# A change to a kernel

A Trainium2 kernel in raw Bass. Each change is traced through the code before it is run; then its result is given, and at the end why.

## The inputs

From the reference program:

~~~python
D_MODEL = 1024
BATCH = 1
SEQ = 1024
DEPTH = 1
N_MIXERS = 3
PLE_DIM = 256
EPS = 1e-6
ATTN_HEADS = 16
ATTN_KV_HEADS = 4
ATTN_HEAD_DIM = 64
WINDOW = 128
ATTN_BLOCK = 128
CONV_WIDTH = 31
SSM_EXPAND = 2
SSM_D_INNER = SSM_EXPAND * D_MODEL
SSM_HEAD_DIM = 64
SSM_HEADS = SSM_D_INNER // SSM_HEAD_DIM
SSM_GROUPS = 8
SSM_STATE = 128
SSM_CONV = 4
SSM_CHUNK = 128
MLP_HIDDEN = 4 * D_MODEL
kernel_name = "hybrid_swa_conformer_ssd_trunk"
~~~

The reference program's inputs, by name, type and shape:

~~~text
x: float32 [1, 1024, 1024]
p: float32 [1, 1, 1024, 256]
mix_norm_g: float32 [1, 1024]
mlp_norm_g: float32 [1, 1024]
ple_norm_g: float32 [1, 1024]
a_wqkv: float32 [1, 1024, 1536]
a_q_norm_g: float32 [1, 64]
a_k_norm_g: float32 [1, 64]
a_sinks: float32 [1, 16]
a_wo: float32 [1, 1024, 1024]
b_w_pw1: float32 [0, 1024, 2048]
b_b_pw1: float32 [0, 2048]
b_w_dw: float32 [0, 31, 1024]
b_b_dw: float32 [0, 1024]
b_ln_g: float32 [0, 1024]
b_ln_b: float32 [0, 1024]
b_w_pw2: float32 [0, 1024, 1024]
b_b_pw2: float32 [0, 1024]
c_w_in: float32 [0, 1024, 6176]
c_w_conv: float32 [0, 4, 4096]
c_b_conv: float32 [0, 4096]
c_dt_bias: float32 [0, 32]
c_A_log: float32 [0, 32]
c_D: float32 [0, 32]
c_norm_g: float32 [0, 2048]
c_w_out: float32 [0, 2048, 1024]
m_w1: float32 [1, 1024, 4096]
m_w2: float32 [1, 4096, 1024]
ple_w_proj: float32 [1, 256, 1024]
ple_w_gate: float32 [1, 1024, 1024]
~~~

## The kernel

This version passes the check below. Parts that the changes do not touch are left out, as marked.

~~~python
from contextlib import ExitStack
import concourse.bass as bass
from concourse import mybir
F32 = mybir.dt.float32
F32R = mybir.dt.float32r
ALU = mybir.AluOpType
ACT = mybir.ActivationFunctionType
AX = mybir.AxisListType
P = 128
BANK = 512
EPS = 1e-6
HI, LO = 0, 1
# ... lines 13 to 19 stand in the diff
    H = sinks.shape[0]
    QKV = wqkv.shape[1]
    KV = (QKV // HD - H) // 2
    G = H // KV
    NB = T // P
    KT = D // P
    NG = w1.shape[1] // BANK
    MT = BANK // P
    PT = p.shape[1] // P
    NC = D // BANK
    GROUPS = KV
    assert (KT, NB, G, KV, HD, NG, PT, NC) == (8, 8, 4, 4, 64, 8, 2, 2)
# ... lines 32 to 43 left out
    with ExitStack() as ctx:
        def sem(name):
            return ctx.enter_context(nc.semaphore(name))
        def sb(name, shape, dt, where=ctx):
            return where.enter_context(nc.sbuf_tensor(name, shape, dt))
# ... lines 49 to 56 left out
        ident = sb("ident", [P, P], F32)
        gq_col = sb("gq_col", [P, 1], F32)
        gq_s = sb("gq_s", [P, 1], F32)
        gk_col = sb("gk_col", [P, 1], F32)
        sink = sb("sink", [P, H], F32)
        nsink = sb("nsink", [P, H], F32)
        half = sb("half", [P, 8], F32)
        warm = sb("warm", [P, 1], F32)
# ... lines 65 to 79 stand in the diff
        xT = sb("xT", [P, 2, KT, P], F32R, in_a)
        kn = sb("kn", [P, 2 * KV * HD], F32, in_a)
        qn = sb("qn", [P, H * HD], F32, in_a)
        qT = sb("qT", [P, H, P], F32R, in_a)
# ... lines 84 to 90 stand in the diff
        xn = sb("xn", [P, D], F32, in_a)
        xb = sb("xb", [P, D], F32, in_a)
        in_a.close()
        in_b = ExitStack()
        uT = sb("uT", [P, 2, KT, T], F32R, in_b)
        hn = sb("hn", [P, D], F32, in_b)
        only_b = ExitStack()
        xr = sb("xr", [P, D], F32, only_b)
        oT = sb("oT", [P, 2, 2, BANK], F32R, only_b)
        only_b.close()
        emb = sb("emb", [P, NB, PT * P], F32, in_b)
# ... lines 102 to 109 stand in the diff
        w1_s = WB[:].rearrange("p (s k n) -> p s k n", s=2, k=KT)
        w2_s = WA[:, 0:8192].rearrange("p (s k n) -> p s k n", s=2, k=MT)
        hid = WA[:, 8192:16384].rearrange("p (s k n) -> p s k n", s=2, k=MT)
        g1_s = WA[:, 0:8192].rearrange("p (s k n) -> p s k n", s=2, k=KT)
# ... lines 114 to 124 stand in the diff
        raw_in = [sem(f"raw_in{i}") for i in range(8)]
        ring_in = [sem(f"ring_in{i}") for i in range(2)]
# ... lines 127 to 142 left out
        x_squared = sem("x_squared")
        x_var = sem("x_var")
        x_rstd = sem("x_rstd")
# ... lines 146 to 148 left out
        xT_ready = sem("xT_ready")
        projected = {X: sem(f"{X}_projected") for X in PARTS}
        squared = {X: sem(f"{X}_squared") for X in PARTS}
        summed = {X: sem(f"{X}_summed") for X in PARTS}
        var_ready = {X: sem(f"{X}_var_ready") for X in PARTS}
        rstd_ready = {X: sem(f"{X}_rstd_ready") for X in PARTS}
        normed = {X: sem(f"{X}_normed") for X in PARTS}
        turned = {X: sem(f"{X}_turned") for X in PARTS}
        T_hi = {X: sem(f"{X}_T_hi") for X in PARTS}
        T_ready = {X: sem(f"{X}_T_ready") for X in PARTS}
        k_shifted = sem("k_shifted")
        v_staged = sem("v_staged")
        v_shifted = sem("v_shifted")
        v_hi = sem("v_hi")
        v_ready = sem("v_ready")
# ... lines 164 to 172 stand in the diff
        pT_hi = sem("pT_hi")
        pT_ready = sem("pT_ready")
# ... lines 175 to 205 left out
        def stand(eng, s, value):
            eng.wait_ge(s, value)
            if not isinstance(value, int):
                eng.sem_inc(passed, 1)
        def wait(eng, s, value):
            if not isinstance(value, int) or value > 0:
                eng.wait_ge(s, value)
        def split_to(kind, k, s):
            return {"kv": lambda: wq_kv[:, s, 2 * k:2 * k + 2, :],
                    "q0": lambda: wq_q[:, s, 2 * k:2 * k + 2, 0:BANK],
                    "q8": lambda: wq_q[:, s, 2 * k:2 * k + 2, BANK:D],
# ... lines 217 to 219 left out
                    "proj": lambda: wp_s[:, s, k, :]}[kind]()
        def shaped(raw, like):
# ... lines 222 to 227 stand in the diff
            return (ps[2], ps[3]) if odd else (ps[0], ps[1])
        @block.sync
        def _(sp):
            sp.dma_start(xb[:], x[0:P, :]).then_inc(x_in, 16)
            sp.dma_start(gain[:], mix_g.partition_broadcast(P)).then_inc(gain_in, 16)
# ... lines 233 to 239 stand in the diff
                sp.wait_ge(xn_ready, b)
# ... lines 241 to 247 stand in the diff
                sp.wait_ge(h_added, 2 * b)
                sp.dma_start(xr[:], x[bass.ds(b * P, P), :]).then_inc(xr_in, 16)
            for k in range(4):
                if k >= 2:
                    sp.wait_ge(w_split, U_W1 + k - 1)
                else:
                    sp.wait_ge(w_split, U_W1)
                sp.dma_start(ring[:, k % 2, :].rearrange("p (k n) -> p k n", k=2),
                             rows_of(w1, k, 0, BANK)).then_inc(ring_in[k % 2], 16)
                if k == 1:
                    sp.wait_ge(biased, H * NB)
                    sp.dma_start(xr[:], x[0:P, :]).then_inc(xr_in, 16)
# ... lines 260 to 292 left out
        def _(pool):
# ... lines 294 to 299 left out
            def row_norm(squares, var_sem, rstd_sem, b):
                stand(pool, squares, b + 1)
                pool.tensor_scalar(row_var[:], row_ssq[:], 1.0 / D, EPS, ALU.mult, ALU.add).then_inc(var_sem, 1)
                pool.wait_ge(var_sem, b + 1)
                pool.tensor_tensor(row_rstd[:], row_var[:], half[:, 0:1], ALU.pow).then_inc(rstd_sem, 1)
            def head_norm(X, b):
                stand(pool, summed[X], b + 1)
                pool.tensor_scalar(var[X][:], ssq[X][:], 1.0 / HD, EPS, ALU.mult, ALU.add).then_inc(var_ready[X], 1)
                pool.wait_ge(var_ready[X], b + 1)
                pool.tensor_tensor(rstd[X][:], var[X][:], half[:, 0:NH[X]], ALU.pow).then_inc(rstd_ready[X], 1)
# ... lines 310 to 321 left out
            def bias_of(h, cols, ready):
                slope = 2.0 ** (-8.0 * (h + 1) / H)
                pool.tensor_scalar(bias[:, h, cols], dist[:, cols], -slope, 1.0, ALU.mult, ALU.mult).then_inc(ready, 1)
            pool.memset(bias[:, :, 0:P], MASKED).then_inc(bias_first, 1)
# ... lines 326 to 333 stand in the diff
                stand(pool, scores_ready, 8 * b)
                copy(kT[:, :, :, 0, :].rearrange("p s v n -> p (s v) n"),
                     kT[:, :, :, 1, :].rearrange("p s v n -> p (s v) n")).then_inc(k_shifted, 1)
# ... lines 337 to 351 stand in the diff
                    shift_k(1)
# ... lines 353 to 363 stand in the diff
            body(NB - 1, last=True)
            for k in range(1, KT, 2):
                pool.wait_ge(wo_hi, k + 1)
                pool.tensor_tensor(wo_s[:, LO, k, :], wo_raw[:, k, :], wo_s[:, HI, k, :].bitcast(F32),
                                   ALU.subtract).then_inc(wo_odd, 1)
            with pool.Fori(0, 2 * NB) as b:
                row_norm(h_squared, h_var, h_rstd, b)
        @block.scalar
        def _(act):
            def hi_unit(u, kind, k, free=()):
                for s, v in free:
                    wait(act, s, v)
                if isinstance(u, int) and u < U_W1:
                    act.wait_ge(raw_in[u % 8], 16 * (u // 8 + 1))
                    raw = RES[:, u % 8, :]
                else:
                    act.wait_ge(ring_in[k % 2], (u - (U_W1 + k % 2)) * 8 + 16)
                    raw = ring[:, k % 2, :]
                dst = split_to(kind, k, HI)
                nc.scalar.activation(dst, shaped(raw, dst), ACT.Copy).then_inc(w_hi, 1)
            def wo_hi_unit(k):
                act.wait_ge(projected["q8"], NB)
                act.wait_ge(wo_in[k], 16)
                nc.scalar.activation(wo_s[:, HI, k, :], wo_raw[:, k, :], ACT.Copy).then_inc(wo_hi, 1)
            def x_squares(b):
                act.wait_ge(x_in, 16 * (b + 1))
                wait(act, xT_done, 2 * b)
                nc.scalar.activation(xn[:], xb[:], ACT.Square, accum_out=row_ssq[:]).then_inc(x_squared, 1)
            def xT_hi_half(b, hf):
                act.wait_ge(xT_done, 2 * b + (1 + hf))
                wait(act, projected["q8"], b)
                nc.scalar.activation(xT[:, HI, 4 * hf:4 * hf + 4, :], tr_bank[hf][:].rearrange("p (k n) -> p k n", k=4),
# ... lines 396 to 411 stand in the diff
                return vz[:, slot, s, HD:(2 * KV + 1) * HD].rearrange("p (v a d) -> p v a d", v=KV, a=2)[:, :, 0, :]
            def v_hi_part(b):
                act.wait_ge(v_staged, b + 1)
                if isinstance(b, int) and b == 0:
                    act.wait_ge(zeros_ready, 2)
                wait(act, v_shifted, b)
# ... lines 418 to 444 stand in the diff
                    wait(act, pv_done, t)
                    nc.scalar.activation(pT[:, HI, kt, :], pT_bank[kt][:], ACT.Copy).then_inc(pT_hi, 1)
            def attention_out(n, j):
# ... lines 448 to 451 left out
                nc.scalar.activation(dst, pv_bank[:, 0:2 * P], ACT.Copy).then_inc(attended, 1)
            def before(n, j, lag):
                return (n, j - lag) if j >= lag else (n - 1, j - lag + GROUPS)
            def body(n, first=False, last=False, x_too=True):
                for j in range(GROUPS):
                    t = 4 * n + j
                    if j == 0:
                        part_squares("q8", n)
# ... lines 460 to 478 stand in the diff
                        v_hi_part(n)
                    if not (first and j < 1):
                        pT_hi_part(t - 1)
                    if j == 1 and x_too:
# ... lines 483 to 492 left out
            def oT_hi_half(b, hf):
# ... lines 494 to 498 left out
                wait(act, wo_half, 2 * b + (hf - 1))
                src = RES[:].rearrange("p b n -> p (b n)")[:, bass.ds(b * D + hf * BANK, BANK)]
                nc.scalar.activation(oT[:, hf, HI, :], src, ACT.Copy).then_inc(oT_hi, 1)
            for col, g in ((gq_col, gq), (gk_col, gk)):
                for a in range(2):
                    act.dma_start(col[a * HD:(a + 1) * HD, :], g.rearrange("(d a) -> d a", a=1)).then_inc(consts_in, 16)
            act.dma_start(sink[:], sinks.partition_broadcast(P)).then_inc(consts_in, 16)
            act.wait_ge(half_ready, 1)
# ... lines 507 to 526 stand in the diff
            body(NB - 2, x_too=False)
            body(NB - 1, last=True, x_too=False)
# ... lines 529 to 531 left out
            def h_squares(b, summed_sem, base, bb):
                act.wait_ge(attended, NB * GROUPS)
                wait(act, uT_done, 2 * bb)
                stand(act, summed_sem, base + 2 * b + 2)
                src = RES[:].rearrange("p b n -> p (b n)")[:, bass.ds(b * D, D)]
                nc.scalar.activation(hn[:], src, ACT.Square, accum_out=row_ssq[:]).then_inc(h_squared, 1)
# ... lines 538 to 618 left out
        def _(dve):
            def lo_unit(u, kind, k):
                raw = RES[:, u % 8, :] if isinstance(u, int) and u < U_W1 else ring[:, k % 2, :]
                dst, top = split_to(kind, k, LO), split_to(kind, k, HI)
                dve.wait_ge(w_hi, u + 1)
                nc.vector.tensor_tensor(dst, shaped(raw, dst), top.bitcast(F32), ALU.subtract).then_inc(w_split, 1)
            def x_norm(b):
                dve.wait_ge(x_rstd, b + 1)
                nc.vector.scalar_tensor_tensor(out=xn[:], in0=xb[:], scalar=row_rstd[:], in1=gain[:],
                                               op0=ALU.mult, op1=ALU.mult).then_inc(xn_ready, 1)
            def xT_lo_half(b, hf):
                dve.wait_ge(xT_hi, 2 * b + (1 + hf))
                nc.vector.tensor_tensor(xT[:, LO, 4 * hf:4 * hf + 4, :], tr_bank[hf][:].rearrange("p (k n) -> p k n", k=4),
                                        xT[:, HI, 4 * hf:4 * hf + 4, :].bitcast(F32),
                                        ALU.subtract).then_inc(xT_ready, 1)
# ... lines 634 to 647 stand in the diff
                    proj_bank[X][:, 0:cols].rearrange("p (h d) -> p h d", d=HD).unsqueeze(2)
                    .to_broadcast([P, NH[X], 2, HD]),
# ... lines 650 to 668 stand in the diff
                dve.wait_ge(v_hi, b + 1)
                nc.vector.tensor_tensor(values(LO), vnext[:].rearrange("p (v d) -> p v d", v=KV),
                                        values(HI).bitcast(F32), ALU.subtract).then_inc(v_ready, 1)
            def add_bias(n, j, first):
                t, i = 4 * n + j, j % 2
                for r in range(G):
                    if r == 0:
                        if first:
                            dve.wait_ge(bias_first, 1 + H)
                        else:
                            dve.wait_ge(bias_full, G * (j + 1))
                        wait(dve, probs_turned, 2 * t - 2)
# ... lines 681 to 703 stand in the diff
                    dve.wait_ge(pT_hi, 2 * t + (1 + kt))
                    nc.vector.tensor_tensor(pT[:, LO, kt, :], pT_bank[kt][:], pT[:, HI, kt, :].bitcast(F32),
                                            ALU.subtract).then_inc(pT_ready, 1)
# ... lines 707 to 739 stand in the diff
                    if last and j == 1:
# ... lines 741 to 746 left out
            def wo_even_unit(k):
                dve.wait_ge(wo_hi, k + 1)
                nc.vector.tensor_tensor(wo_s[:, LO, k, :], wo_raw[:, k, :], wo_s[:, HI, k, :].bitcast(F32),
                                        ALU.subtract).then_inc(wo_even, 1)
            def oT_lo_half(b, hf):
                dve.wait_ge(oT_hi, 2 * b + (hf + 1))
                nc.vector.tensor_tensor(oT[:, hf, LO, :], flat[:, bass.ds(b * D + hf * BANK, BANK)],
                                        oT[:, hf, HI, :].bitcast(F32), ALU.subtract).then_inc(oT_ready, 1)
            dve.wait_ge(consts_in, 16 * 5)
            nc.vector.tensor_scalar(nsink[:], sink[:], -1.0, None, ALU.mult)
            nc.vector.tensor_scalar(gq_s[:], gq_col[:], HD ** -0.5, None, ALU.mult).then_inc(scales_ready, 1)
# ... lines 758 to 778 stand in the diff
            body(NB - 2, x_too=False)
            body(NB - 1, last=True, x_too=False)
            pT_lo_part(NB * GROUPS - 1)
            def add_attention(b, odd):
# ... lines 783 to 785 left out
                for c in range(NC):
                    nc.vector.tensor_tensor(flat[:, bass.ds(b * D + c * BANK, BANK)], ps[2 * odd + c][:],
                                            xr[:, c * BANK:(c + 1) * BANK], ALU.add).then_inc(h_added, 1)
# ... lines 789 to 825 left out
            def hid_lo_part(g, i):
                cols = slice((i // MT) * BANK, (i // MT + 1) * BANK)
# ... lines 828 to 830 left out
            def add_group(g, b, c):
                dve.wait_ge(w2_done, 16 * g + (2 * b + c + 1))
                wait(dve, h_summed, 16 * g + (2 * b + c - 15))
                cols = slice(c * BANK, (c + 1) * BANK)
# ... lines 835 to 860 left out
            def add_gated(s):
                c, b = s // NB, s % NB
                cols = slice(c * BANK, (c + 1) * BANK)
# ... lines 864 to 871 left out
            for q in range(4):
                cols = slice((q % 2) * BANK, (q % 2 + 1) * BANK)
                dve.wait_ge(eT_hi, q + 1)
                nc.vector.tensor_tensor(eT[:, LO, q // 2, cols], ps[q][:], eT[:, HI, q // 2, cols].bitcast(F32),
                                        ALU.subtract).then_inc(eT_ready, 1)
            for k in range(PT):
                lo_unit(U_PROJ + k, "proj", k)
            add_gated(0)
            add_gated(1)
            for s in range(2, NB * NC):
                if s < 6:
                    lo_unit(U_GATE1 + s - 2, "gate1", s - 2)
                add_gated(s)
        @block.tensor
        def _(pe):
# ... lines 887 to 892 stand in the diff
                        kt = 4 * hf + k
                        mm = nc.tensor.transpose(tr_bank[hf][:, k * P:(k + 1) * P], xn[:, kt * P:(kt + 1) * P], ident[:])
# ... lines 895 to 908 stand in the diff
                    for i, (s, m) in enumerate(PASSES):
                        mm = nc.tensor.matmul(proj_bank[X][:], xT[:, s, kt, :], w[:, m, kt, at:at + BANK],
                                              start=(kt == 0 and i == 0), stop=(kt == KT - 1 and i == 2))
# ... lines 912 to 944 stand in the diff
                    for m in (HI, LO):
                        mm = nc.tensor.matmul(dst, qT[:, G * j + r, :], kT[:, m, j, :, :].rearrange("p a n -> p (a n)"),
                                              start=(m == HI), stop=(m == LO))
                    if r % 2 == 1:
                        mm.then_inc(scores_ready, 1)
            def turn_probs(n, j):
                t = 4 * n + j
                pe.wait_ge(probs_ready, t + 1)
                wait(pe, pT_ready, 2 * t)
                for kt in range(2):
                    for r in range(G):
                        mm = nc.tensor.transpose(pT_bank[kt][:, pos(r) * P:(pos(r) + 1) * P],
                                                 probs[:, j % 2, r, kt * P:(kt + 1) * P], ident[:])
                    mm.then_inc(probs_turned, 1)
            def weigh_values(n, j):
# ... lines 960 to 962 left out
                wait(pe, attended, t)
                done = 0
                for kt in range(2):
                    for s, m in PASSES:
                        for odd in range(2):
                            at = 2 * HD * j + (0 if odd else HD)
                            mm = nc.tensor.matmul(pv_bank[:, 0:2 * P], vz[:, kt, s, at:at + 2 * HD],
# ... lines 970 to 972 left out
                mm.then_inc(pv_done, 1)
            def before(n, j, lag):
# ... lines 975 to 995 stand in the diff
                        weigh_values(*before(n, j, 2))
                    if not (first and j < 1):
# ... lines 998 to 1004 stand in the diff
                        pe.wait_ge(biased, H * NB)
                wait(pe, h_added, 2 * b - 2)
                for hf in range(2):
                    pe.wait_ge(oT_ready, 2 * b + (hf + 1))
                    for k in range(4):
                        for c in range(NC):
                            for i, (s, m) in enumerate(PASSES):
                                mm = nc.tensor.matmul(ps[2 * odd + c][:], oT[:, hf, s, k * P:(k + 1) * P],
                                                      wo_s[:, m, 4 * hf + k, c * BANK:(c + 1) * BANK],
                                                      start=(hf == 0 and k == 0 and i == 0),
# ... lines 1015 to 1025 stand in the diff
            body(NB - 1, last=True)
            project_out(1, True)
# ... lines 1028 to 1030 left out
            def turn_h(b, bb, banks):
                pe.wait_ge(hn_ready, bb + 1)
                if isinstance(bb, int) and bb < 2:
                    pe.wait_ge(pT_ready, 2 * NB * GROUPS)
                    pe.wait_ge(attended, NB * GROUPS)
                wait(pe, uT_ready, 2 * bb - 2)
                for hf in range(2):
                    for k in range(4):
                        kt = 4 * hf + k
                        mm = nc.tensor.transpose(banks[hf][:, k * P:(k + 1) * P], hn[:, kt * P:(kt + 1) * P], ident[:])
# ... lines 1041 to 1049 left out
            def group(g, first=False, last=False):
                for i in range(2 * MT):
# ... lines 1052 to 1060 left out
                    for kt in range(KT):
                        for q, (s, r) in enumerate(PASSES):
                            mm = nc.tensor.matmul(ps[i % 4][:], w1_s[:, s, kt, m * P:(m + 1) * P],
# ... lines 1064 to 1070 left out
                for b in range(NB):
# ... lines 1072 to 1076 left out
                    for c in range(NC):
                        a = 2 * b + c
                        wait(pe, h_summed, 16 * g + (a - 3))
                        for k in range(MT):
                            for q, (s, r) in enumerate(PASSES):
                                mm = nc.tensor.matmul(ps[4 + a % 4][:], hid[:, s, k, b * P:(b + 1) * P],
# ... lines 1083 to 1091 left out
            def gate(s):
# ... lines 1093 to 1102 left out
                for kt in range(KT):
                    for q, (u, m) in enumerate(PASSES):
                        mm = nc.tensor.matmul(ps[4 + s % 2][:], uT[:, u, kt, b * P:(b + 1) * P], w[:, m, kt, :],
                                              start=(kt == 0 and q == 0), stop=(kt == KT - 1 and q == 2))
                mm.then_inc(gate_done, 1)
            def embed(s):
# ... lines 1109 to 1113 left out
                for k in range(PT):
                    for q, (u, m) in enumerate(PASSES):
                        mm = nc.tensor.matmul(ps[6 + s % 2][:], eT[:, u, k, b * P:(b + 1) * P],
# ... lines 1117 to 1124 left out
            for q in range(4):
                for i in range(4):
                    b = (q % 2) * 4 + i
                    mm = nc.tensor.transpose(ps[q][:, i * P:(i + 1) * P], emb[:, b, (q // 2) * P:(q // 2 + 1) * P],
# ... lines 1129 to 1155 left out
~~~

## The check

Each version is built for the chip and then run in the instruction-level simulator with its race detector on. The run must end, and the outputs must be finite and agree with the reference within bounds. A version can fail by a data race, a semaphore race, a deadlock, NaN or inf, wrong values, a read of memory that it has not written, or a refusal by the build. The simulator fills memory that was never written with NaN and refuses most reads of bytes that still belong to an earlier tile.

## Change 1, to the kernel above

~~~diff
--- before.py
+++ after.py
@@ -13,7 +13,7 @@
 PASSES = ((HI, HI), (HI, LO), (LO, HI))
 MASKED = -1e30
 Q8_HEAD, Q8_TAIL = range(0, 6), range(6, 8)
-PARTS = ("kv", "q0", "q8")
+PARTS = ("q0", "k", "q8")
 def trunk_layer(nc, x, p, mix_g, mlp_g, ple_g, wqkv, gq, gk, sinks, wo, w1, w2, w_proj, w_gate, out):
     T, D = x.shape
     HD = gq.shape[0]
@@ -65,15 +65,12 @@
         row_ssq = sb("row_ssq", [P, 1], F32)
         row_var = sb("row_var", [P, 1], F32)
         row_rstd = sb("row_rstd", [P, 1], F32)
-        NH = {"kv": KV, "q0": H // 2, "q8": H // 2}
+        NH = {"k": KV, "q0": H // 2, "q8": H // 2}
         ssq = {X: sb(f"{X}_ssq", [P, NH[X]], F32) for X in PARTS}
         var = {X: sb(f"{X}_var", [P, NH[X]], F32) for X in PARTS}
         rstd = {X: sb(f"{X}_rstd", [P, NH[X]], F32) for X in PARTS}
         nmax = sb("nmax", [P, 2, G], F32)
         rmax = sb("rmax", [P, 2, G], F32)
-        dsink = sb("dsink", [P, 2, G], F32)
-        esink = sb("esink", [P, 2, G], F32)
-        esum = sb("esum", [P, 2, G], F32)
         denom = sb("denom", [P, 2, G], F32)
         rden = sb("rden", [P, 2, G], F32)
         in_a = ExitStack()
@@ -84,7 +81,7 @@
         kT = sb("kT", [P, 2, KV, 2, P], F32R, in_a)
         vnext = sb("vnext", [P, KV * HD], F32, in_a)
         vz = sb("vz", [P, 2, 2, (2 * KV + 1) * HD], F32R, in_a)
-        probs = sb("probs", [P, 2, G, 2 * P], F32, in_a)
+        probs = sb("probs", [P, 2, G, 2 * P + 1], F32, in_a)
         pT = sb("pT", [P, 2, 2, BANK], F32R, in_a)
         bias = sb("bias", [P, H, 2 * P], F32, in_a)
         dist = sb("dist", [P, 2 * P], F32, in_a)
@@ -102,8 +99,7 @@
         act_buf = sb("act_buf", [P, 2, BANK], F32, in_b)
         in_b.close()
         sig = act_buf
-        heads = {"kv": kn, "q0": qn, "q8": qn}
-        squares = {"kv": kn, "q0": qn, "q8": kn}
+        heads = {"k": kn, "q0": qn, "q8": qn}
         wq_q = WA[:].rearrange("p (s k n) -> p s k n", s=2, k=KT)
         wq_kv = WB[:].rearrange("p (s k n) -> p s k n", s=2, k=KT)
         wo_s = WA[:].rearrange("p (s k n) -> p s k n", s=2, k=KT)
@@ -114,11 +110,11 @@
         wp_s = WA[:, 8192:12288].rearrange("p (s k n) -> p s k n", s=2, k=PT)
         eT = WA[:, 12288:16384].rearrange("p (s k n) -> p s k n", s=2, k=PT)
         ps = [ctx.enter_context(nc.psum_tensor(f"bank{i}", [P, BANK], F32)) for i in range(8)]
-        proj_bank = {"kv": ps[0], "q0": ps[1], "q8": ps[0]}
+        pv_bank = ps[7]
+        proj_bank = {"k": ps[0], "q0": ps[1], "q8": ps[0]}
         score_bank = (ps[2], ps[3])
         pT_bank = (ps[4], ps[5])
         tr_bank = (ps[6], ps[1])
-        pv_bank = ps[7]
         consts_in = sem("consts_in")
         gain_in = sem("gain_in")
         x_in = sem("x_in")
@@ -164,9 +160,8 @@
         scores_ready = sem("scores_ready")
         biased = sem("biased")
         nmax_ready = sem("nmax_ready")
-        dsink_ready = sem("dsink_ready")
+        sink_placed = sem("sink_placed")
         exps_done = sem("exps_done")
-        denom_ready = sem("denom_ready")
         rden_ready = sem("rden_ready")
         probs_ready = sem("probs_ready")
         probs_turned = sem("probs_turned")
@@ -222,6 +217,8 @@
             return raw if len(like.shape) == 2 else raw.rearrange("p (k n) -> p k n", k=like.shape[1])
         def pos(r):
             return (r % 2) * 2 + r // 2
+        def turn_bank(X, hf):
+            return ps[1] if X == "q0" and hf == 1 else ps[6]
         def b_banks(odd):
             return (ps[6], ps[7]) if odd else (ps[4], ps[5])
         def d_banks(odd):
@@ -233,7 +230,7 @@
             for u in range(U_W1):
                 if u >= 8:
                     sp.wait_ge(w_split, u - 8 + 1)
-                col = (2 * BANK, 0, BANK)[u // 4]
+                col = (0, 2 * BANK, BANK)[u // 4]
                 sp.dma_start(RES[:, u % 8, :].rearrange("p (k n) -> p k n", k=2),
                              rows_of(wqkv, u % 4, col, BANK)).then_inc(raw_in[u % 8], 16)
             with sp.Fori(1, NB) as b:
@@ -241,7 +238,7 @@
                 sp.dma_start(xb[:], x[bass.ds(b * P, P), :]).then_inc(x_in, 16)
             sp.wait_ge(xn_ready, NB)
             sp.dma_start(gain[:], mlp_g.partition_broadcast(P)).then_inc(gain_in, 16)
-            sp.wait_ge(projected["kv"], NB)
+            sp.wait_ge(projected["k"], NB)
             for k in range(KT):
                 sp.dma_start(wo_raw[:, k, :], wo[k * P:(k + 1) * P, :]).then_inc(wo_in[k], 16)
             def load_residual(b):
@@ -326,8 +323,8 @@
             for h in range(H):
                 bias_of(h, slice(P, 2 * P), bias_first)
             row_norm(x_squared, x_var, x_rstd, 1)
-            head_norm("kv", 0)
             head_norm("q0", 0)
+            head_norm("k", 0)
             def copy(to, what):
                 return pool.tensor_scalar(to, what.bitcast(F32), 1.0, 1.0, ALU.mult, ALU.mult)
             def shift_k(b):
@@ -337,15 +334,29 @@
             def shift_v(b):
                 stand(pool, pv_done, 4 * b)
                 copy(vz[:, 0], vz[:, 1]).then_inc(v_shifted, 1)
+            def place_sinks(n, j):
+                t, i = 4 * n + j, j % 2
+                if not isinstance(t, int) or t >= 2:
+                    stand(pool, exps_done, t - 1)
+                pool.tensor_scalar(probs[:, i, :, 2 * P], sink[:, G * j:G * j + G], 1.0, 1.0, ALU.mult,
+                                   ALU.mult).then_inc(sink_placed, 1)
             def body(n, x_too=True, last=False):
                 head_norm("q8", n)
+                place_sinks(n, 1)
+                place_sinks(n, 2)
+                if not last:
+                    head_norm("q0", n + 1)
                 shift_v(n)
+                if x_too and not last:
+                    row_norm(x_squared, x_var, x_rstd, n + 2)
+                place_sinks(n, 3)
                 if not last:
-                    head_norm("kv", n + 1)
-                    if x_too:
-                        row_norm(x_squared, x_var, x_rstd, n + 2)
-                    head_norm("q0", n + 1)
+                    head_norm("k", n + 1)
                     shift_k(n + 1)
+                    place_sinks(n + 1, 0)
+            pool.wait_ge(consts_in, 16 * 5)
+            place_sinks(0, 0)
+            place_sinks(0, 1)
             head_norm("q8", 0)
             for j in range(GROUPS):
                 if j == 3:
@@ -353,11 +364,15 @@
                 pool.wait_ge(biased, G * (j + 1))
                 for r in range(G):
                     bias_of(G * j + r, slice(0, P), bias_full)
+                if j == 0:
+                    place_sinks(0, 2)
                 if j == 1:
-                    head_norm("kv", 1)
+                    head_norm("q0", 1)
                     row_norm(x_squared, x_var, x_rstd, 2)
+                    place_sinks(0, 3)
                 if j == 2:
-                    head_norm("q0", 1)
+                    head_norm("k", 1)
+            place_sinks(1, 0)
             with pool.Fori(1, NB - 2) as n:
                 body(n)
             body(NB - 2, x_too=False)
@@ -396,16 +411,16 @@
                                      ACT.Copy).then_inc(xT_hi, 1)
             def part_squares(X, b):
                 act.wait_ge(projected[X], b + 1)
-                if X == "kv":
+                if X == "q0":
                     wait(act, summed["q8"], b)
-                if X == "q0":
-                    wait(act, turned["q8"], 2 * b)
+                if X == "k":
+                    act.wait_ge(summed["q0"], b + 1)
                 if X == "q8":
-                    act.wait_ge(turned["kv"], b + 1)
+                    act.wait_ge(turned["k"], b + 1)
                 cols = NH[X] * HD
-                nc.scalar.activation(squares[X][:, 0:cols], proj_bank[X][:, 0:cols], ACT.Square).then_inc(squared[X], 1)
+                nc.scalar.activation(kn[:, 0:cols], proj_bank[X][:, 0:cols], ACT.Square).then_inc(squared[X], 1)
             def stage_v(b):
-                act.wait_ge(projected["kv"], b + 1)
+                act.wait_ge(projected["k"], b + 1)
                 wait(act, v_ready, b)
                 nc.scalar.activation(vnext[:], ps[0][:, KV * HD:2 * KV * HD], ACT.Copy).then_inc(v_staged, 1)
             def values(slot, s):
@@ -418,27 +433,26 @@
                 nc.scalar.activation(values(1, HI), vnext[:].rearrange("p (v d) -> p v d", v=KV),
                                      ACT.Copy).then_inc(v_hi, 1)
             def k_hi_part(b):
-                act.wait_ge(turned["kv"], b + 1)
+                act.wait_ge(turned["k"], b + 1)
                 if isinstance(b, int) and b == 0:
                     act.wait_ge(zeros_ready, 2)
                 wait(act, k_shifted, b)
                 nc.scalar.activation(kT[:, HI, :, 1, :], ps[6][:].rearrange("p (a n) -> p a n", a=KV),
-                                     ACT.Copy, scale=gk_col[:]).then_inc(T_hi["kv"], 1)
-            def q_hi_part(X, b):
-                for hf in range(2):
-                    j = (0 if X == "q0" else 2) + hf
-                    act.wait_ge(turned[X], 2 * b + (1 + hf))
-                    wait(act, scores_ready, 8 * b + (2 * j - 6))
-                    nc.scalar.activation(qT[:, G * j:G * j + G, :], tr_bank[hf][:].rearrange("p (a n) -> p a n", a=G),
-                                         ACT.Copy, scale=gq_s[:]).then_inc(T_hi[X], 1)
+                                     ACT.Copy, scale=gk_col[:]).then_inc(T_hi["k"], 1)
+            def q_hi_part(X, b, hf):
+                j = (0 if X == "q0" else 2) + hf
+                act.wait_ge(turned[X], 2 * b + (1 + hf))
+                wait(act, scores_ready, 8 * b + (2 * j - 6))
+                nc.scalar.activation(qT[:, G * j:G * j + G, :], turn_bank(X, hf)[:].rearrange("p (a n) -> p a n", a=G),
+                                     ACT.Copy, scale=gq_s[:]).then_inc(T_hi[X], 1)
             def exps(n, j):
                 t, i = 4 * n + j, j % 2
                 act.wait_ge(nmax_ready, t + 1)
+                act.wait_ge(sink_placed, t + 1)
                 for r in range(G):
-                    nc.scalar.activation(probs[:, i, r, :], probs[:, i, r, :], ACT.Exp, bias=nmax[:, i, r:r + 1],
-                                         accum_out=esum[:, i, r:r + 1])
-                act.wait_ge(dsink_ready, t + 1)
-                nc.scalar.activation(esink[:, i, :], dsink[:, i, :], ACT.Exp).then_inc(exps_done, 1)
+                    ex = nc.scalar.activation(probs[:, i, r, :], probs[:, i, r, :], ACT.Exp, bias=nmax[:, i, r:r + 1],
+                                              accum_out=denom[:, i, r:r + 1])
+                ex.then_inc(exps_done, 1)
             def pT_hi_part(t):
                 for kt in range(2):
                     act.wait_ge(probs_turned, 2 * t + (1 + kt))
@@ -460,19 +474,21 @@
                         if not last:
                             xT_hi_half(n + 1, 0)
                             xT_hi_half(n + 1, 1)
+                    if j == 2:
+                        q_hi_part("q8", n, 1)
+                    if j == 3 and not last:
+                        q_hi_part("q0", n + 1, 0)
+                        q_hi_part("q0", n + 1, 1)
+                    exps(n, j)
+                    if j == 1:
+                        if not last:
+                            part_squares("q0", n + 1)
+                        q_hi_part("q8", n, 0)
                     if j == 2 and not last:
+                        part_squares("k", n + 1)
                         stage_v(n + 1)
                     if j == 3 and not last:
                         k_hi_part(n + 1)
-                    exps(n, j)
-                    if j == 1:
-                        if not last:
-                            part_squares("kv", n + 1)
-                        q_hi_part("q8", n)
-                    if j == 2 and not last:
-                        part_squares("q0", n + 1)
-                    if j == 3 and not last:
-                        q_hi_part("q0", n + 1)
                     if not (first and j < 2):
                         attention_out(*before(n, j, 2))
                     if j == 1:
@@ -507,20 +523,21 @@
             nc.scalar.activation(warm[:], half[:, 0:1], ACT.Exp)
             x_squares(0)
             for k in range(4):
-                hi_unit(k, "kv", k)
+                hi_unit(k, "q0", k)
             xT_hi_half(0, 0)
             xT_hi_half(0, 1)
             for k in range(4):
-                hi_unit(4 + k, "q0", k)
+                hi_unit(4 + k, "kv", k)
             x_squares(1)
-            part_squares("kv", 0)
-            stage_v(0)
+            part_squares("q0", 0)
             for k in range(4):
                 hi_unit(8 + k, "q8", k)
             act.wait_ge(scales_ready, 1)
-            part_squares("q0", 0)
+            part_squares("k", 0)
+            stage_v(0)
+            q_hi_part("q0", 0, 0)
+            q_hi_part("q0", 0, 1)
             k_hi_part(0)
-            q_hi_part("q0", 0)
             body(0, first=True)
             with act.Fori(1, NB - 2) as n:
                 body(n)
@@ -634,14 +651,16 @@
             def head_sums(X, b):
                 dve.wait_ge(squared[X], b + 1)
                 cols = NH[X] * HD
-                nc.vector.tensor_reduce(ssq[X][:], squares[X][:, 0:cols].rearrange("p (h d) -> p h d", d=HD), AX.X,
+                nc.vector.tensor_reduce(ssq[X][:], kn[:, 0:cols].rearrange("p (h d) -> p h d", d=HD), AX.X,
                                         ALU.add).then_inc(summed[X], 1)
             def head_scale(X, b):
                 dve.wait_ge(rstd_ready[X], b + 1)
-                if X == "kv":
+                if X == "k":
                     dve.wait_ge(v_staged, b + 1)
                 if X == "q8":
                     dve.wait_ge(turned["q0"], 2 * b + 2)
+                if X == "q0":
+                    wait(dve, turned["q8"], 2 * b)
                 cols = NH[X] * HD
                 nc.vector.tensor_tensor(
                     heads[X][:].rearrange("p (h a d) -> p h a d", a=2, d=HD),
@@ -650,19 +669,18 @@
                     rstd[X][:].unsqueeze(2).unsqueeze(3).to_broadcast([P, NH[X], 2, HD]), ALU.mult
                 ).then_inc(normed[X], 1)
             def k_lo_part(b):
-                dve.wait_ge(T_hi["kv"], b + 1)
+                dve.wait_ge(T_hi["k"], b + 1)
                 nc.vector.scalar_tensor_tensor(
                     out=kT[:, LO, :, 1, :], in0=ps[6][:].rearrange("p (a n) -> p a n", a=KV),
                     scalar=gk_col[:], in1=kT[:, HI, :, 1, :].bitcast(F32), op0=ALU.mult,
-                    op1=ALU.subtract).then_inc(T_ready["kv"], 1)
-            def q_lo_part(X, b):
-                for hf in range(2):
-                    j = (0 if X == "q0" else 2) + hf
-                    low = qT[HD:P, G * j:G * j + G, :]
-                    dve.wait_ge(T_hi[X], 2 * b + (1 + hf))
-                    nc.vector.scalar_tensor_tensor(
-                        out=low, in0=tr_bank[hf][HD:P, :].rearrange("p (a n) -> p a n", a=G), scalar=gq_s[HD:P, :],
-                        in1=low.bitcast(F32), op0=ALU.mult, op1=ALU.subtract).then_inc(T_ready[X], 1)
+                    op1=ALU.subtract).then_inc(T_ready["k"], 1)
+            def q_lo_part(X, b, hf):
+                j = (0 if X == "q0" else 2) + hf
+                low = qT[HD:P, G * j:G * j + G, :]
+                dve.wait_ge(T_hi[X], 2 * b + (1 + hf))
+                nc.vector.scalar_tensor_tensor(
+                    out=low, in0=turn_bank(X, hf)[HD:P, :].rearrange("p (a n) -> p a n", a=G), scalar=gq_s[HD:P, :],
+                    in1=low.bitcast(F32), op0=ALU.mult, op1=ALU.subtract).then_inc(T_ready[X], 1)
             def v_lo_part(b):
                 def values(s):
                     return vz[:, 1, s, HD:(2 * KV + 1) * HD].rearrange("p (v a d) -> p v a d", v=KV, a=2)[:, :, 0, :]
@@ -681,23 +699,21 @@
                     if r % 2 == 0:
                         stand(dve, scores_ready, 2 * t + (1 + r // 2))
                     nc.vector.tensor_tensor_reduce(
-                        probs[:, i, r, :], score_bank[r // 2][:, (r % 2) * 2 * P:(r % 2 + 1) * 2 * P],
+                        probs[:, i, r, 0:2 * P], score_bank[r // 2][:, (r % 2) * 2 * P:(r % 2 + 1) * 2 * P],
                         bias[:, G * j + r, :], 1.0, 0.0, ALU.add, ALU.max, rmax[:, i, r:r + 1]).then_inc(biased, 1)
                 dve.wait_ge(biased, 4 * t + 4)
                 nc.vector.scalar_tensor_tensor(out=nmax[:, i, :], in0=rmax[:, i, :], scalar=-1.0,
                                                in1=nsink[:, G * j:G * j + G], op0=ALU.mult,
                                                op1=ALU.min).then_inc(nmax_ready, 1)
-                dve.wait_ge(nmax_ready, t + 1)
-                nc.vector.tensor_tensor(dsink[:, i, :], nmax[:, i, :], nsink[:, G * j:G * j + G],
-                                        ALU.subtract).then_inc(dsink_ready, 1)
+            def invert(n, j):
+                t, i = 4 * n + j, j % 2
+                dve.wait_ge(exps_done, t + 1)
+                nc.vector.reciprocal(rden[:, i, :], denom[:, i, :]).then_inc(rden_ready, 1)
             def scale_probs(n, j):
                 t, i = 4 * n + j, j % 2
-                dve.wait_ge(exps_done, t + 1)
-                nc.vector.tensor_tensor(denom[:, i, :], esum[:, i, :], esink[:, i, :], ALU.add).then_inc(denom_ready, 1)
-                dve.wait_ge(denom_ready, t + 1)
-                nc.vector.reciprocal(rden[:, i, :], denom[:, i, :]).then_inc(rden_ready, 1)
                 dve.wait_ge(rden_ready, t + 1)
-                nc.vector.tensor_tensor(probs[:, i], probs[:, i], rden[:, i, :].unsqueeze(2).to_broadcast([P, G, 2 * P]),
+                nc.vector.tensor_tensor(probs[:, i, :, 0:2 * P], probs[:, i, :, 0:2 * P],
+                                        rden[:, i, :].unsqueeze(2).to_broadcast([P, G, 2 * P]),
                                         ALU.mult).then_inc(probs_ready, 1)
             def pT_lo_part(t):
                 for kt in range(2):
@@ -707,33 +723,40 @@
             def body(n, first=False, last=False, x_too=True):
                 for j in range(GROUPS):
                     t = 4 * n + j
+                    if j == 0:
+                        head_sums("q8", n)
+                    if j == 2:
+                        q_lo_part("q8", n, 1)
+                    if j == 3 and not last:
+                        head_scale("k", n + 1)
                     add_bias(n, j, first)
                     if j == 0:
-                        head_sums("q8", n)
                         if not last:
                             xT_lo_half(n + 1, 0)
                             xT_lo_half(n + 1, 1)
                         head_scale("q8", n)
-                    if j == 2 and not last:
-                        head_scale("kv", n + 1)
+                    if j == 2:
+                        if not last:
+                            head_scale("q0", n + 1)
+                        if x_too:
+                            x_norm(n + 2)
                     if j == 3 and not last:
-                        head_scale("q0", n + 1)
-                        k_lo_part(n + 1)
-                    scale_probs(n, j)
+                        q_lo_part("q0", n + 1, 0)
+                        q_lo_part("q0", n + 1, 1)
+                    invert(n, j)
                     if j == 1:
                         if not last:
-                            head_sums("kv", n + 1)
-                        q_lo_part("q8", n)
+                            head_sums("q0", n + 1)
+                        q_lo_part("q8", n, 0)
+                    scale_probs(n, j)
                     if j == 2 and not last:
-                        head_sums("q0", n + 1)
+                        head_sums("k", n + 1)
                     if j == 3 and not last:
-                        q_lo_part("q0", n + 1)
+                        k_lo_part(n + 1)
                     if not (first and j < 1):
                         pT_lo_part(t - 1)
                     if j == 1:
                         v_lo_part(n)
-                    if j == 2 and x_too:
-                        x_norm(n + 2)
                     if last and j < 2:
                         for k in range(4 * j, 4 * j + 4, 2):
                             wo_even_unit(k)
@@ -758,21 +781,22 @@
             dve.wait_ge(gain_in, 16)
             x_norm(0)
             for k in range(4):
-                lo_unit(k, "kv", k)
+                lo_unit(k, "q0", k)
             xT_lo_half(0, 0)
             xT_lo_half(0, 1)
             for k in range(4):
-                lo_unit(4 + k, "q0", k)
+                lo_unit(4 + k, "kv", k)
             x_norm(1)
-            head_sums("kv", 0)
+            head_sums("q0", 0)
             for k in range(4):
                 lo_unit(8 + k, "q8", k)
                 if k == 1:
-                    head_scale("kv", 0)
-            head_sums("q0", 0)
+                    head_scale("q0", 0)
+            head_sums("k", 0)
+            q_lo_part("q0", 0, 0)
+            q_lo_part("q0", 0, 1)
+            head_scale("k", 0)
             k_lo_part(0)
-            head_scale("q0", 0)
-            q_lo_part("q0", 0)
             body(0, first=True)
             with dve.Fori(1, NB - 2) as n:
                 body(n)
@@ -887,6 +911,7 @@
             def turn_x(b):
                 pe.wait_ge(ident_ready, 1)
                 pe.wait_ge(xn_ready, b + 1)
+                wait(pe, T_ready["k"], b)
                 wait(pe, T_ready["q0"], 2 * b)
                 for hf in range(2):
                     for k in range(4):
@@ -895,14 +920,11 @@
                     mm.then_inc(xT_done, 1)
             def project(X, b, first_block=False, kts=range(KT)):
                 pe.wait_ge(xT_ready, 2 * b + 2)
-                if X == "kv":
+                if X == "k":
                     wait(pe, normed["q8"], b)
-                if X == "q0":
-                    wait(pe, T_ready["q8"], 2 * b)
                 if X == "q8":
-                    pe.wait_ge(normed["kv"], b + 1)
-                    pe.wait_ge(v_staged, b + 1)
-                w, at = {"kv": (wq_kv, 0), "q0": (wq_q, 0), "q8": (wq_q, BANK)}[X]
+                    pe.wait_ge(normed["k"], b + 1)
+                w, at = {"k": (wq_kv, 0), "q0": (wq_q, 0), "q8": (wq_q, BANK)}[X]
                 for kt in kts:
                     if first_block and kt % 2 == 0:
                         pe.wait_ge(w_split, 4 * PARTS.index(X) + kt // 2 + 1)
@@ -912,33 +934,31 @@
                 if kts[-1] == KT - 1:
                     mm.then_inc(projected[X], 1)
             def turn_k(b):
-                pe.wait_ge(normed["kv"], b + 1)
-                if isinstance(b, int) and b == 0:
-                    pe.wait_ge(xT_ready, 1)
-                wait(pe, T_ready["q8"], 2 * b - 1)
+                pe.wait_ge(normed["k"], b + 1)
+                pe.wait_ge(T_ready["q0"], 2 * b + 1)
                 for v in range(KV):
                     mm = nc.tensor.transpose(ps[6][:, v * P:(v + 1) * P], kn[:, v * P:(v + 1) * P], ident[:])
-                mm.then_inc(turned["kv"], 1)
-            def turn_q(X, b, after_x=True):
+                mm.then_inc(turned["k"], 1)
+            def turn_q(X, b, hf, after_x=True):
                 pe.wait_ge(normed[X], b + 1)
-                for hf in range(2):
-                    if X == "q0" and hf == 0:
-                        pe.wait_ge(T_ready["kv"], b + 1)
-                    if X == "q0" and hf == 1:
-                        if isinstance(b, int) and b == 0:
-                            pe.wait_ge(xT_ready, 2)
-                    if X == "q8" and after_x:
-                        pe.wait_ge(xT_ready, 2 * b + (3 + hf))
-                    if X == "q8" and not after_x:
-                        pe.wait_ge(T_ready["q0"], 2 * b + (1 + hf))
-                    for a in range(4):
-                        mm = nc.tensor.transpose(tr_bank[hf][:, a * P:(a + 1) * P],
-                                                 qn[:, (4 * hf + a) * P:(4 * hf + a + 1) * P], ident[:])
-                    mm.then_inc(turned[X], 1)
+                if X == "q0" and hf == 0:
+                    if isinstance(b, int) and b == 0:
+                        pe.wait_ge(xT_ready, 2)
+                    wait(pe, T_ready["q8"], 2 * b)
+                if X == "q8" and hf == 0:
+                    pe.wait_ge(T_ready["k"], b + 1)
+                    if after_x:
+                        pe.wait_ge(xT_ready, 2 * b + 3)
+                if X == "q8" and hf == 1:
+                    pe.wait_ge(T_ready["q8"], 2 * b + 1)
+                for a in range(4):
+                    mm = nc.tensor.transpose(turn_bank(X, hf)[:, a * P:(a + 1) * P],
+                                             qn[:, (4 * hf + a) * P:(4 * hf + a + 1) * P], ident[:])
+                mm.then_inc(turned[X], 1)
             def scores(n, j):
                 t = 4 * n + j
                 pe.wait_ge(T_ready["q0" if j < 2 else "q8"], 2 * n + (1 + j % 2))
-                pe.wait_ge(T_ready["kv"], n + 1)
+                pe.wait_ge(T_ready["k"], n + 1)
                 wait(pe, biased, 4 * t)
                 for r in range(G):
                     dst = score_bank[r // 2][:, (r % 2) * 2 * P:(r % 2 + 1) * 2 * P]
@@ -975,21 +995,24 @@
                 return (n, j - lag) if j >= lag else (n - 1, j - lag + GROUPS)
             def body(n, first=False, last=False):
                 for j in range(GROUPS):
-                    scores(n, j)
                     if j == 0:
                         project("q8", n, first_block=first, kts=Q8_TAIL)
-                        if not last:
-                            turn_x(n + 1)
+                    if j == 2:
+                        turn_q("q8", n, 1)
+                    scores(n, j)
+                    if j == 0 and not last:
+                        turn_x(n + 1)
                     if j == 1:
                         if not last:
-                            project("kv", n + 1)
-                        turn_q("q8", n, after_x=not last)
+                            project("q0", n + 1)
+                        turn_q("q8", n, 0, after_x=not last)
                     if j == 2 and not last:
-                        project("q0", n + 1)
+                        project("k", n + 1)
                     if j == 3 and not last:
+                        turn_q("q0", n + 1, 0)
+                        turn_q("q0", n + 1, 1)
+                        project("q8", n + 1, kts=Q8_HEAD)
                         turn_k(n + 1)
-                        project("q8", n + 1, kts=Q8_HEAD)
-                        turn_q("q0", n + 1)
                     if last and j == 2:
                         project_out(0, False)
                     if not (first and j < 2):
@@ -998,7 +1021,8 @@
                         turn_probs(*before(n, j, 1))
             def project_out(b, odd):
                 if isinstance(b, int) and b < 2:
-                    pe.wait_ge(T_ready["q8"], 2 * NB)
+                    pe.wait_ge(normed["q8"], NB)
+                    pe.wait_ge(T_ready["q0"], 2 * NB)
                     pe.wait_ge(wo_even, KT // 2)
                     pe.wait_ge(wo_odd, KT // 2)
                     if b == 1:
@@ -1015,11 +1039,12 @@
                                                       stop=(hf == 1 and k == 3 and i == 2))
                     mm.then_inc(wo_half, 1)
             turn_x(0)
-            project("kv", 0, first_block=True)
             project("q0", 0, first_block=True)
+            project("k", 0, first_block=True)
+            turn_q("q0", 0, 0)
+            turn_q("q0", 0, 1)
+            project("q8", 0, first_block=True, kts=Q8_HEAD)
             turn_k(0)
-            project("q8", 0, first_block=True, kts=Q8_HEAD)
-            turn_q("q0", 0)
             body(0, first=True)
             with pe.Fori(1, NB - 1) as n:
                 body(n)
~~~

### Trace

1. The hunks in order.
- PARTS becomes ("q0","k","q8").
- NH is re-keyed. `dsink`, `esink` and `esum` go.
- `probs` grows from 2 * P to 2 * P + 1 columns.
- The `squares` map goes, so all squares land in `kn`.
- `pv_bank` moves up in the text and stays ps[7]; k uses ps[0].
- `sink_placed` replaces `dsink_ready` and `denom_ready`.
- `turn_bank` puts every turned q on ps[6], except q0 hf 1 on ps[1].
- SP: column order of the wqkv loads, and one renamed wait.
- Pool: `place_sinks` is added and the norms are reordered.
- ACT: the squares waits, `q_hi_part` per half, `exps` over 257 columns into `denom`.
- DVE: `invert` is split from `scale_probs`, and moves in `body`.
- PE: waits in `turn_x`, `project`, `turn_k`, `turn_q`, the body order, and `project_out`.

2. Weight order. Units 0-3 load column 0 (q0), 4-7 column 1024 (k and v), 8-11 column 512 (q8). ACT and DVE name them q0, kv, q8. `project` waits `4 * PARTS.index(X) + kt // 2 + 1`, with q0=0, k=1, q8=2. They agree.

3. Does anything overwrite ps[6] too early? In block n the order is x(n+1) hf 0, q8 hf 0, q8 hf 1, q0(n+1) hf 0, k(n+1). The waits are `T_ready["k"]` at b=n+1 in `turn_x`, `xT_ready` 2n+3, `T_ready["q8"]` 2n+1, then 2(n+1), and `T_ready["q0"]` 2(n+1)+1. Each names the last DVE reader of the preceding tenant, and that reader waited for ACT's T_hi, or xT_hi for x. Closed.

4. ps[0] and ps[1]. `project("q0", b)` waits only `xT_ready` 2b+2, which covers the x reader of ps[1]; the previous q0 turn was covered by `turn_x` through T_ready q0 2b. q0 hf 1 enters ps[1] after `normed["q0"]`. For ps[0], `project("q8")` waits `normed["k"]`, whose `head_scale` waits `v_staged`, so dropping the direct wait loses nothing. `project("k")` waits `normed["q8"]`.

5. `kn` and `qn`. Squares go q0 (after summed q8 b), k (after summed q0 b+1), then the scaled k heads (after rstd k, hence summed k), then q8 squares (after turned k). In `qn`, q8 waits turned q0 2b+2 and q0 waits turned q8 2b. No overlap in time.

6. Sink column. The calls run t=0,1,2,3,4 in the prologue, then 4n+1, 4n+2, 4n+3, 4n+4 in each body but the last, which stops at 4n+3, so `sink_placed` t+1 names the right slot. For t=5 the wait is exps_done 4, so exps 3, the last user of slot 1, is finished. `scale_probs` and the transposes touch columns 0 to 255 only. `sink` is covered by `pool.wait_ge(consts_in, 16 * 5)`. The arithmetic also holds: exp(sink + nmax) equals the old exp(nmax - nsink).

7. `denom[:, i]` is rewritten at t after nmax_ready t+1. Its reader, the reciprocal of t-2, was waited out through `rden_ready` in `scale_probs(t-2)`. On ACT only the last exp increments; the PSUM page of the Trainium skill calls the ScalarE queue strict FIFO. Closed.

8. Is there a cycle? Take n=1. Pool needs summed q8, exps 3, exps 4, summed q0(2) (DVE j=1, after exps 5, whose sink is already placed), pv_done 4 (PE j=1), x_squared (ACT j=1), exps 5, summed k(2) (DVE j=2), scores_ready 16 (PE j=3), exps 6 (ACT j=2). DVE at j=2 needs x_rstd(3) and q0 rstd(2), both from pool work that hangs only on j ≤ 1. DVE at j=3 needs k rstd, which follows j=2. At n=7 the branches under `not last` drop out cleanly. No cycle among printed lines.

9. Space: `in_a.close()` precedes `in_b`, so the two stacks share bytes, and `probs` changed size. Bytes per partition from the common base, `in_a`: xT 0-8192, kn to 10240, qn to 14336, qT to 22528, kT to 30720, vnext to 31744, vz to 40960, probs now 2*4*257*4 = 8224 to 49184, pT to 57376, bias to 73760, dist to 74784, xn to 78880, xb to 82976. The total grows by only 32 bytes, and 96 were freed outside.
`in_b`: uT 65536, hn to 69632, xr 69632-73728, oT 73728-81920.
Before the change bias ended at 73728, exactly where oT starts. Now the last 32 bytes of bias lie under oT's first 32. That is `bias[:, 15, 248:256]` against `oT[:, 0, HI, 0:8]`. An allocator that rounds sizes up would not undo the shift.

10. Is oT written while bias is still needed? Bias head 15 is last read in `add_bias(7, 3)`. In PE's last body, `if last and j == 2: project_out(0, False)` stands after scores(7,2) and before scores(7,3). `project_out` does `pe.wait_ge(oT_ready, 2 * b + (hf + 1))`, so it needs oT_ready 1 and 2. Those follow `oT_hi_half(0, 0)`, whose `nc.scalar.activation(oT[:, hf, HI, :], src, ACT.Copy)` writes the shared bytes. Some waits of `oT_hi_half` are left out, but no wait can postpone the write past `add_bias(7, 3)`: that needs scores(7,3), which PE issues only after `project_out(0)`. So the overwrite always precedes the read. By contrast the xr load waits `biased` H * NB and is safe.

11. Race or wrong value? The earlier read at (6,3) precedes ACT's write: ACT has passed nmax_ready of that group. The later read follows it through oT_hi, oT_ready, scores_ready. Everything is ordered, so no race detector need object; the bytes are written and finite.

12. Effect: head 15, block 7, local keys 120 to 127 get rounded attention outputs of block 0 as bias. For query rows 0 to 119 all eight are future keys that should carry the mask, and for later rows some are. Ordinary numbers unmask them, so eight future keys enter a softmax over about 130 keys. That is an error of percents in one head of 128 rows, carried through wo, in a kernel that splits operands into HI and LO for near-fp32 accuracy.

13. Weighing: the semaphore rework closes everywhere it was followed. The 32-byte shift is certain on every schedule the printed lines allow. A simulator tracking tile ownership might name it a stale read instead, but both tensors are live raw allocations over the same bytes, so finite wrong values in the last block are the forecast.

Verdict before the run: it gives wrong values (chance of passing: 7 in 100).

### Result

The version read memory that it had not written, or went out of bounds.

~~~text
RuntimeError: Attempt to read data for sbuf tensor bias (id: 45) accessed memory that's potentially conflicting with
  - oT (line 48, 
~~~

## Trying a fix

Steps 9 and 10 found it: the cut message has `bias` read where `oT` was written, the 32 bytes that `2 * P + 1` columns in `probs` pushed under `oT`. A repair must start `oT` past `bias`; padding before it keeps the sink column.

~~~diff
--- before.py
+++ after.py
@@ -94,4 +94,5 @@
         only_b = ExitStack()
         xr = sb("xr", [P, D], F32, only_b)
+        oT_gap = sb("oT_gap", [P, 8], F32, only_b)
         oT = sb("oT", [P, 2, 2, BANK], F32R, only_b)
         only_b.close()
~~~

`oT` now runs from 73760 to 81952, starting where `bias` ends and lying over `dist`, `xn` and `xb` as before the change. It stays below the 82976 of `in_a`, so the peak does not grow. Its first half now reaches 32 bytes into `act_buf`, but PE reads that half before the second. The likelier risk is a later fault that the stopped run hid, such as a race at a left-out wait. Chance of passing: 80 in 100.

The patched version passed the check.

The pass confirms that the 32-byte overlap was the fault and that no second fault hid behind it in the check; the patched version was not run on a chip. The patch cures it: `oT` now starts past `bias`, no wait is added, and the whole change stays. It gives up 32 bytes inside `only_b`. The same padding before `xr` would also move `oT` clear; not run. Starting `oT` past `bias` is not the only possible repair, as "must" has it: the first write of `oT` could instead be held until after `add_bias(7, 3)`, with the ACT and DVE calls that fill `oT` for block 0 moved later too, and `project_out(0, False)` moved behind `scores(7, 3)`. The waits before the first write of `act_buf` stand in left-out lines, so that its first 32 bytes, now under the first half of `oT`, are safe rests on the pass, not on the printed code.

## Why change 1 failed

The deciding rule, that a tensor's bytes may not be reused while what they hold is still to be read, comes from the check and the message. Before the change no wait protected these lines: `bias` simply ended exactly where `oT` began. By the code's ordering, a chip would use attention values as bias there; not run.

The trace in hindsight. Steps 9 and 10 reached the real cause with correct bytes. Step 11 stopped short: "Everything is ordered, so no race detector need object; the bytes are written and finite." It weighed the race detector and NaN, and left out a third test, which the check's own text prints: the simulator "refuses most reads of bytes that still belong to an earlier tile". That pointed to tracking by tile, so a read through `bias` of bytes last written as `oT` could be refused before any output was compared.

Step 13 raised this possibility and dropped it because "both tensors are live raw allocations over the same bytes". The code says otherwise about the stacks: `in_a.close()` stands before `in_b`, so the allocator had already released `bias` when `oT` was placed.

Step 12 has a small slip: for "later rows some" of the eight keys are future, but for query row 127 none is. Its estimate of the error is not run. The trace named no second fault, and the patched version showed none.

To carry over. When a tensor in a closed, reused allocation stack changes size, recompute its span and that of every later tensor against the tensors laid over them, and check that the last read of the old tensor, reads after it is written again aside, is ordered before the first write of the new one on shared bytes. If an ordered overwrite precedes the old tensor's read, and the old tensor is not written again in between, expect this simulator to refuse most such reads before values are compared.
